# A change to a kernel

A Trainium2 kernel in raw Bass. Each change is traced through the code before it is run; then its result is given, and at the end why.

## The inputs

From the reference program:

~~~python
D_MODEL = 1024
BATCH = 1
SEQ = 512
DEPTH = 1
CHUNK = 64
MIX_WIDTH = D_MODEL
ATTN_WIDTH = MIX_WIDTH // 2
N_HEADS = 8
HEAD_DIM = ATTN_WIDTH // N_HEADS
POOL_WIDTH = MIX_WIDTH - ATTN_WIDTH
POOL_WINDOWS = (2, 4, 8, 16)
N_POOL_GROUPS = len(POOL_WINDOWS)
POOL_GROUP = POOL_WIDTH // N_POOL_GROUPS
IN_WIDTH = 3 * ATTN_WIDTH + N_HEADS + POOL_WIDTH
D_FF = -(-(8 * D_MODEL) // (3 * 256)) * 256
Q_BLOCK = 128
EPS = 1e-6
DEPTH_2 = 2
ROPE_THETA = 500000.0
NORM_EPS = 1e-6
N_MIXERS = 2
DA_HEADS = 8
DA_HEAD_DIM = D_MODEL // (2 * DA_HEADS)
DA_ROT = DA_HEAD_DIM // 4
MLA_HEADS = 16
MLA_Q_RANK = 384
MLA_KV_RANK = 256
MLA_NOPE = 64
MLA_ROPE = 32
MLA_V = 64
FFN_HIDDEN = 2816
CONV_WIDTH = 3
N_DA_LAYERS = (DEPTH_2 + N_MIXERS - 1) // N_MIXERS
N_MLA_LAYERS = DEPTH_2 // N_MIXERS
_drawn_inputs = setup_inputs
def setup_inputs(seed=0):
    out = dict(first_inputs(seed))
    for name, value in second_inputs(seed + 1).items():
        if name != "x":
            out[name + "_2"] = value
    return out
def setup_inputs(seed=0):
    import zlib
    import numpy as np
    out = dict(_drawn_inputs(seed))
    spreads = {}
    factors = {'attn_norm_g_2': 4.182,
     'ffn_norm_g_2': 6.633,
     'da_lam_q1_2': 8.0,
     'da_subln_g_2': 7.915,
     'mla_q_norm_g_2': 21.463,
     'mla_kv_norm_g_2': 23.728,
     'ffn_conv_b_2': 6.418,
     'final_norm_g_2': 32.286}
    for name, (base, spread) in spreads.items():
        noise = np.random.default_rng([zlib.crc32(name.encode()), seed]).standard_normal(out[name].shape)
        drawn = base * np.exp(spread * noise) if base else spread * noise
        out[name] = __import__('jax').numpy.asarray(drawn.astype(out[name].dtype))
    for name, factor in factors.items():
        out[name] = (out[name] * factor).astype(out[name].dtype)
    return out
~~~

## The kernel

This version passes the check below. Parts that the changes do not touch are left out, as marked.

~~~python
from contextlib import ExitStack
import concourse.bass as bass
from concourse import mybir
P = 128
S = 512
D = 1024
SLOT = 1024
FW = 528
EPS = 1e-6
PARTS = (range(0, 4), range(4, 8), range(8, 11))
BIG = float(2.0 ** 100)
F32 = mybir.dt.float32
# ... lines 13 to 27 left out
NT, NFS, NB, NRAW, NSP = 41, 9, 8, 2, 3
STN = 8
# ... lines 30 to 57 left out
        self.kind = kind
        for name, value in fields.items():
            object.__setattr__(self, name, value)
class Group:
    done = turned = two = False
# ... lines 63 to 66 left out
        self.i, self.free, self.ready = i, [], []
class Ring:
# ... lines 69 to 74 left out
    def put(self, s, *done):
        s.free = list(done)
        self.fr.append(s)
# ... lines 78 to 84 left out
def counts(items):
    out = []
    for x in items:
        if isinstance(x, list):
            out += counts(x)
        elif x is not None:
            out.append(x)
    return out
# ... lines 93 to 100 left out
def takes(kind, eng, f):
# ... lines 102 to 107 left out
    if eng == "pe":
# ... lines 109 to 112 left out
        if kind == "gemm_t":
# ... lines 114 to 129 left out
    if eng == "act":
        if kind in ("hi", "square"):
            return act(width_of(f["src"]), 0 if isinstance(f["scale"], float) else 1)
# ... lines 133 to 141 left out
    if eng == "dve":
        if kind == "lo":
            n = width_of(f["src"])
            return dve(n) if f["scale"] is None else 1.45 * dve(n) if f["from_x"] else 1.1 * dve(n)
# ... lines 146 to 159 left out
def build(nc, a, out):
    with ExitStack() as ctx:
# ... lines 162 to 169 left out
        R = sb("R", [P, NT, S], F32R)
        KT = sb("KT", [P, 16, S], F32R)
# ... lines 172 to 175 left out
        CN = sb("CN", [P, C_END], F32)
        VEC = sb("VEC", [P, V_END], F32)
        SM = sb("SM", [P, 672], F32)
        BK = [ctx.enter_context(nc.psum_tensor(f"bk{i}", [P, S], F32)) for i in range(NB)]
# ... lines 180 to 191 left out
        def emit(kind, **fields):
# ... lines 193 to 197 left out
            steps.append(Step(kind, fields))
# ... lines 199 to 204 left out
        def emit(kind, **fields):
# ... lines 206 to 216 left out
                        tiled[0] = kind == "pair"
# ... lines 218 to 220 left out
            steps.append(st)
            return st
        def step(kind, **fields):
            return kind, fields
# ... lines 225 to 233 left out
        def spawn(gen, rank=1):
            serial[0] += 1
            strands.append(Strand(gen, (rank, serial[0])))
            return strands[-1]
        def run():
            while strands:
# ... lines 240 to 250 left out
                for s in strands:
                    if s.next is not None:
                        eng = next(iter(SIGNALS[s.next[0]]))
                        can.append((begins(eng, s.next[1].get("after", ())), eng, s))
# ... lines 255 to 268 left out
        taken = {"gemm": 0, "one": 0}
        cap = {"gemm": NB, "one": 4, "kept": 0}
        def bank(use="one"):
# ... lines 272 to 277 left out
        def put_bank(b, *done):
            taken[b.use] -= 1
            banks.put(b, *done)
# ... lines 281 to 290 left out
        def fill(pair, n=0):
# ... lines 292 to 296 left out
        def ticket():
            t = Group()
            queue.append(t)
            return t
        def fill_by(t, pairs):
            while queue[0] is not t:
                yield None
            for p in pairs:
# ... lines 305 to 309 left out
        def halves(dst_h, dst_l, src, after, scale=None, free=(), from_x=False):
            hi = yield step("hi", dst=dst_h, src=src, scale=1.0 if scale is None else scale, after=counts([*after, *free]))
            lo = yield step("lo", dst=dst_l, src=src, high=dst_h, scale=scale, from_x=from_x, after=[hi.act])
            return lo.dve
        def split_pair(pair, src, after, scale=None, rows=slice(0, P), from_x=False):
            h, l = pair.h, pair.l
            lo = yield from halves(R[rows, h.i, :], R[rows, l.i, :], src, after, scale, h.free + l.free, from_x)
# ... lines 317 to 319 left out
        def chunk(nk, width, *pieces):
            chunks.append((nk, width, pieces))
        def wap(w, r0, nk, c0, cw):
            return w[r0:r0 + nk * P, c0:c0 + cw].rearrange("(t p) c -> p t c", p=P)
        w_in, w_out = a["w_in"][0], a["w_out"][0]
        w_gate, w_up, w_down = a["w_gate"][0], a["w_up"][0], a["w_down"][0]
        qkv, da_o = a["da_w_qkv_2"][0], a["da_w_o_2"][0]
        m_in, uq, ukv, m_o = a["mla_w_in_2"][0], a["mla_w_uq_2"][0], a["mla_w_ukv_2"][0], a["mla_w_o_2"][0]
        up2, dn2 = a["ffn_w_up_2"], a["ffn_w_down_2"]
        def plan_qk(w, g, qo, ko, nks=(2, 2, 2, 2)):
            k = 0
            for n in nks:
                chunk(n, 512, (0, wap(w, k * P, n, qo + g * 256, 256)), (256, wap(w, k * P, n, ko + g * 256, 256)))
                k += n
        def plan_v(w, g, vo, extra):
            if extra:
                for k, n in ((0, 3), (3, 3), (6, 2)):
                    chunk(n, 264, (0, wap(w, k * P, n, vo + g * 256, 256)), (256, wap(w, k * P, n, extra, 8)))
            else:
                for k in (0, 4):
                    chunk(4, 256, (0, wap(w, k * P, 4, vo + g * 256, 256)))
        def plan_rows(w, r0, nk, cs=(0, 512)):
            for c in cs:
                for k in range(0, nk, 2):
                    chunk(2, 512, (0, wap(w, r0 + k * P, 2, c, 512)))
        def plan_last_rows(w, r0):
            for k in (0, 1):
                chunk(1, 1024, (0, wap(w, r0 + k * P, 1, 0, 1024)))
        def plan_ffn(part, pieces, down, kept=False):
            for fb in PARTS[part]:
                for k in range(0, 8, 2):
                    chunk(2, 512, *[(256 * n, wap(w, k * P, 2, o + 256 * fb, 256)) for n, (w, o) in enumerate(pieces)])
            if kept:
                for k in range(0, 2 * len(PARTS[part]), 2):
                    for c in (0, 512):
                        chunk(2, 512, (0, wap(down, PARTS[part][0] * 256 + k * P, 2, c, 512)))
            else:
                plan_rows(down, PARTS[part][0] * 256, 2 * len(PARTS[part]))
        for g in (0, 1):
            plan_qk(w_in, g, 0, 512, (2, 2, 2, 2) if g else (1, 1, 2, 2, 2))
            plan_v(w_in, g, 1024, 1536 if g == 0 else 0)
        for k in range(0, 8, 2):
            chunk(2, 512, (0, wap(w_in, k * P, 2, 1544, 512)))
        plan_rows(w_out, 0, 2)
        plan_rows(w_out, 256, 2, (0,))
        chunk(4, 128, (0, a["w_pool"][0].rearrange("g c d -> c g d")))
        plan_rows(w_out, 256, 2, (512,))
        plan_rows(w_out, 512, 4)
        for part in range(len(PARTS)):
# ... lines 369 to 375 stand in the diff
        for part in range(len(PARTS)):
            plan_ffn(part, ((up2[0], 0), (up2[0], 2816)), dn2[0])
        for k in range(0, 8, 2):
            chunk(2, 384, (0, wap(m_in, k * P, 2, 0, 384)))
        for k, n in ((0, 3), (3, 3), (6, 2)):
            chunk(n, 288, (0, wap(m_in, k * P, n, 384, 288)))
        for g in range(4):
            chunk(2, 384, (0, wap(uq, 0, 2, g * 384, 384)))
            chunk(1, 384, (0, wap(uq, 256, 1, g * 384, 384)))
            chunk(2, 512, (0, wap(ukv, 0, 2, g * 512, 512)))
            if g == 2:
                plan_rows(m_o, 0, 2)
        for g in (1, 2):
            plan_rows(m_o, g * 256, 2)
        plan_last_rows(m_o, 768)
        for part in range(len(PARTS)):
            plan_ffn(part, ((up2[1], 0), (up2[1], 2816)), dn2[1], part == len(PARTS) - 1)
        landed, lands, w_split, w_low, w_used = [], {}, {}, {}, {}
        kept = len(chunks) - 2 * len(PARTS[-1])
        def home(n):
# ... lines 396 to 398 left out
            pairs = [KT[:, 2 * q:2 * q + 2, :].rearrange("p a c -> p (a c)") for q in range(8)]
            pairs += [PT[:, x, y * SLOT:y * SLOT + SLOT] for x in (0, 1) for y in (0, 1)]
            return pairs[j], pairs[len(PARTS[-1]) * 2 + j]
        raw_cnt = [0] * NRAW
        for n, (nk, width, pieces) in enumerate(chunks):
            raw_cnt[n % NRAW] += 16 * len(pieces)
            landed.append(raw_cnt[n % NRAW])
# ... lines 406 to 434 left out
        def gemm_f(X, nk_total, nm, evict, m0=0):
            bk, k = [None] * nm, 0
            while k < nk_total:
                n, nk, split = yield from weights()
                xs = [X[k + j] for j in range(nk)]
                while any(x.ready is None for x in xs):
# ... lines 441 to 451 left out
        def gemm_t(X, nk_total, width, evict):
            bk, k = [None] * 4, 0
            while k < nk_total:
                n, nk, split = yield from weights()
                xs = [X[k + j] for j in range(nk)]
                while any(x.ready is None for x in xs):
                    yield None
                for t in range(4):
                    if bk[t] is None:
                        bk[t] = yield from bank("gemm")
                    st = yield step("gemm_t", n=n, t=t, bank=bk[t].i, width=width, xs=[(x.h.i, x.l.i) for x in xs], start=k == 0,
                                    stop=k + nk == nk_total, after=counts([split, *[x.ready for x in xs], *(bk[t].free if k == 0 else [])]))
                    if t == 3:
                        w_used[n] = st.pe
                    if k + nk == nk_total:
                        spawn(evict(t, bk[t], st.pe))
                k += nk
# ... lines 469 to 477 left out
        class Norm:
            rooted = spread = b = None
            shut, uses, squared, late = False, 0, None, False
            def __init__(self, g=0, split=True, cols=None, sq_cols=None, bc=True, inv_d=1.0 / D, scaled=False):
# ... lines 482 to 485 left out
                self.X = [Pair() for _ in range(8)] if split else []
# ... lines 487 to 493 left out
            def make(self, f):
                yield from fill(self.X[f])
                sc = self.cols[:, f:f + 1] if self.cols is not None else col(self.g + f)
                yield from split_pair(self.X[f], XT[:, f, :], x_done[f], sc, from_x=True)
            def square(self, f, which):
                sc = 1.0 if which == 0 else self.sq_cols[:, f:f + 1]
                while self.late and any(x.ready is None for x in self.X):
                    yield None
                s = yield from fslot()
                sq = yield step("square", dst=FS[:, s.i, 0:S], src=XT[:, f, :], scale=sc, after=counts([x_done[f], s.free]))
# ... lines 504 to 515 left out
            def total(self):
# ... lines 517 to 526 left out
                o, rooted = yield from root(BK[bk.i][:, 0:4], 4, r.inv_d, [st.pe])
                if n == 2:
                    q = small(8)
                    st = yield step("both_in", q=q, r=o, x=BK[bk.i][:, 4:8], after=[rooted])
                    put_bank(bk, st.dve)
# ... lines 532 to 534 left out
                    r.rooted = st.dve
                else:
                    put_bank(bk, rooted)
                    r.r = r.r1 = o
                    if r.scaled:
                        r.r8 = small(4)
                        st = yield step("eighth", dst=r.r8, src=o, after=[rooted])
                        rooted = st.dve
                    r.rooted = rooted
# ... lines 544 to 546 left out
                st = yield step("over", bank=bk.i, r=r.r1, after=counts([bk.free, r.rooted]))
# ... lines 548 to 551 left out
                put_bank(bk, st.act)
# ... lines 553 to 560 left out
            def free_x(self, *done):
                for pair in self.X:
                    drop(pair, *done)
        x_done = [[] for _ in range(8)]
        def add_x(nxt=None):
            def ev(m, bk, done):
                st = yield step("add", m=m, bank=bk.i, after=counts([done, x_done[m]]))
                x_done[m] = [st.dve]
                put_bank(bk, st.dve)
# ... lines 570 to 572 left out
        def residual(O, nk, nxt=None):
            for c in (0, 1):
                yield from gemm_f(O, nk, 4, add_x(nxt), m0=4 * c)
            for pair in O:
                drop(pair, newest_use())
        def last_residual(O, nxt):
            ws, add = [], add_x(nxt)
            for ms in (range(6), range(6, 8)):
                bk = {}
                for k in (0, 1):
                    if len(ws) == k:
                        ws.append((yield from weights()))
                    n, _, split = ws[k]
                    while O[k].ready is None:
                        yield None
                    for m in ms:
                        if k == 0:
                            bk[m] = yield from bank("gemm")
                        st = yield step("gemm_f", n=n, m=m, bank=bk[m].i, xs=[(O[k].h.i, O[k].l.i)], start=k == 0, stop=k == 1,
                                        after=counts([split, O[k].ready, *(bk[m].free if k == 0 else [])]))
# ... lines 593 to 596 left out
            for pair in O:
# ... lines 598 to 616 left out
        N = Norm(g=V_N1)
        flags = Group()
        flags.consts = flags.vec = flags.conv = False
        def warm():
# ... lines 621 to 625 left out
            put_bank(b, st.pe)
        def x_in(f):
# ... lines 628 to 631 left out
            if f < 4:
                tok_free.append(turned.pe)
# ... lines 634 to 638 left out
            yield from fill(N.X[f])
            cut = yield from split_pair(N.X[f], BK[b.i][:, :], [turned.pe], col(V_N1 + f))
            spawn(x_copy(f, b, cut))
        def x_copy(f, b, cut):
            st = yield step("x_copy_a" if f % 2 else "x_copy_v", f=f, bank=b.i, after=[cut])
            x_done[f] = [st.act if f % 2 else st.dve]
            put_bank(b, *x_done[f])
            cap["one"] = 4
            N.feed(f, made=True)
        def vectors(lo, hi):
            b = yield from bank()
            st = yield step("vec", bank=b.i, src=FS[0:hi, stg[0].i, 0:P], lo=lo, hi=hi, after=counts([b.free, (s_n1 if lo == 0 else s_st, 16 if lo == 0 else 128)]))
            put_bank(b, st.act)
            flags.vec = True
        def constants():
            while any(x.ready is None for x in N.X):
# ... lines 655 to 661 left out
            put_bank(b, st.act)
# ... lines 663 to 666 left out
        cap["one"] = 3
# ... lines 668 to 676 left out
        def turn_heads(c0, width, n, after, ups, put):
            b = yield from bank()
            st = yield step("heads", bank=b.i, c0=c0 + n * width, width=width, after=counts([b.free, after]))
            ups.append(st.pe)
            done = yield from put(n, BK[b.i], st.pe)
            put_bank(b, *done)
# ... lines 683 to 703 left out
        def paired(groups, kind, lag, bundles):
            gated = kind == "fg"
            pairs = [(G, h) for G in groups for h in (0, 1)]
            heads = [(n, c) for n in range(len(pairs)) for c in ((0, 1) if gated else (0,))]
            order = [(n, spec) for n in range(len(pairs)) for spec in bundles]
# ... lines 709 to 711 left out
            def key_rows(n):
                G, h = pairs[n]
# ... lines 714 to 716 left out
                st = yield step("key_row", dst=R[:, ck.i, :], src=G.ck, pair=G.p0 + h, after=counts([ck.free, G.ck_done]))
                ck.ready = [st.act]
                G.ckh[h] = ck
            def bundle(m):
                n, spec = order[m]
                G, h = pairs[n]
# ... lines 723 to 728 left out
                q, kidx, parts, bs = G.Q[h], G.kbase + 4 * h, [], []
                for group in spec:
                    two = []
                    for c in (0, 1):
                        b = yield from bank()
                        two.append(b)
                    bs.append(two)
                    o = 0
                    for i in group:
                        parts.append((i, o, [b.i for b in two]))
                        o += (i + 1) * P
                gate, more = (None, []) if ck is None else ((G.cq.i, ck.i), [ck.ready, G.cq.ready])
                st = yield step("pair", parts=parts, q=(q.h.i, q.l.i), kidx=kidx, gate=gate,
                                after=counts([*[b.free for two in bs for b in two], q.ready, kready[kidx], *more]))
# ... lines 743 to 750 left out
                for group, two in zip(spec, bs):
                    for c, b in enumerate(two):
                        spawn(one_bank(n, group, c, b, st.pe))
            def one_bank(n, group, c, b, scored):
# ... lines 755 to 766 left out
                put_bank(b, ex.act)
            def softmax_two(n, i):
                G, h = pairs[n]
                u, nk = 4 * n + i, (i + 1) * P
                while any(x not in state.units or None in state.units[x].p_done for x in range(u - i, u + 1)):
# ... lines 772 to 792 left out
            def turn_p(place, head, i, p, done):
# ... lines 794 to 804 left out
                put_bank(b, lo)
                state.halves[head, i] = lo
            def values(head):
                n, c = heads[head]
                G, h = pairs[n]
                while state.headed < head or any((head, i) not in state.halves for i in range(4)) or G.vready is None:
                    yield None
                odd, pair = head % 2, G.O[h]
# ... lines 813 to 815 left out
                ready = counts([b.free, [state.halves[head, i] for i in range(4)], G.vready])
                if G.two:
                    st = yield step("value_two", bank=b.i, odd=odd, vs=two_columns(G, 2 * h + c), after=ready)
                else:
                    vs = [(G.V[j // 2].h.i, G.V[j // 2].l.i, (j % 2) * 256 + h * P) for j in range(4)]
# ... lines 821 to 824 left out
                if not G.left:
# ... lines 826 to 828 left out
                    for v in G.V:
# ... lines 830 to 834 left out
            for n in range(len(pairs)):
# ... lines 836 to 849 left out
        def two_columns(G, head):
            return [((G.V[j // 2].h, G.V[j // 2].l)[j % 2].i, head * P) for j in range(4)]
        def half_out(G, pair, odd, b, done):
            rows = slice(64 * odd, 64 * odd + 64)
            h, l = R[rows, pair.h.i, :], R[rows, pair.l.i, :]
            s = yield from fslot()
            rest = FS[64:128, s.i, 0:S]
            hi = yield step("hi", dst=h, src=BK[b.i][0:64, :], scale=1.0, after=counts([done, pair.h.free, pair.l.free]))
            st = yield step("o_rest", dst=rest, src=BK[b.i][0:64, :], high=h, after=counts([hi.act, s.free]))
            st = yield step("o_both", dst=l, src=BK[b.i][64:128, :], rest=rest, after=[st.dve])
            lo = st.dve
            put_bank(b, lo)
            fsl.put(s, lo)
            pair.half.append(lo)
# ... lines 864 to 867 left out
        def normed_out(G, pair, b, done, ez, squared_z):
            ev, sq = (yield from fslot()), (yield from fslot())
            squared = yield step("o_sq", dst=FS[:, sq.i, 0:S], bank=b.i, after=counts([done, sq.free]))
            copied = yield step("o_copy", dst=FS[:, ev.i, 0:S], bank=b.i, scale=G.subg, after=counts([done, ev.free]))
            put_bank(b, squared.act, copied.act)
# ... lines 873 to 877 left out
            put_bank(b2, st.dve)
            r, rooted = yield from root_of(v, 4, st.dve)
            b3 = yield from bank()
            st = yield step("over", bank=b3.i, r=r, after=counts([b3.free, rooted]))
            t1 = yield step("o_scale", dst=FS[:, ev.i, 0:S], bank=b3.i, after=[st.pe, copied.act])
            put_bank(b3, t1.dve)
# ... lines 884 to 887 left out
        def attention(groups, lag):
# ... lines 889 to 894 left out
            def unit(u):
                G, h, i = units[u]
                nk, o, two = (i + 1) * P, u % STN * 8, u // 8
                while (state.scored < u or u > state.turned + lag or not (G.turned and flags.consts and h < G.heads)
                       or two > 1 and two - 2 not in state.inverse):
                    yield None
                nm, z = ST[:, o:o + 1], zs[two % 2][:, u % 8:u % 8 + 1]
                b = yield from bank()
                q, kidx = G.Q[h], G.kbase + 2 * h
# ... lines 904 to 910 left out
                ex = yield step("exp", dst=FS[:, p.i, 0:nk], src=BK[b.i][:, 0:nk], bias=nm, z=z,
                                after=counts([mx.dve, p.free, state.inverse.get(two - 2)]))
                exped[u] = ex.act
                put_bank(b, ex.act)
# ... lines 915 to 925 left out
                put_bank(b, lo)
                state.halves[u] = lo
            def inverse(two):
                mine = range(8 * two, 8 * two + 8)
                while any(u not in exped for u in mine) or two > 1 and two - 2 not in state.wide:
                    yield None
                before = state.wide[two - 2][1] if two > 1 else None
                st = yield step("z_inverse", z=zs[two % 2], rz=rzs[two % 2], after=counts([[exped[u] for u in mine], before]))
                state.inverse[two] = st.dve
                s = yield from fslot()
                st = yield step("z_wide", dst=FS[:, s.i, 0:S], rz=rzs[two % 2], after=counts([st.dve, s.free]))
                state.wide[two] = (s, st.pool)
            def values(n):
                G, h, _ = units[4 * n]
                us = range(4 * n, 4 * n + 4)
                while state.headed < n or any(u not in state.halves for u in us) or G.vready is None:
                    yield None
                odd, pair, two = h % 2, G.O[h // 2], n // 2
                b = yield from bank()
                st = yield step("value_two", bank=b.i, odd=odd, vs=two_columns(G, h), after=counts([b.free, [state.halves[u] for u in us], G.vready]))
                ptfree[odd] = [st.pe]
                state.headed = n + 1
                if h == 3:
# ... lines 949 to 951 left out
                    for v in G.V:
# ... lines 953 to 958 left out
                both = yield step("o_sum", dst=FS[rows, s.i, 0:S], src=BK[b.i][0:64, :], after=[low.act])
                put_bank(b, both.dve)
                state.summed[n] = both.dve
                if not odd:
                    return
                while n - 1 not in state.summed or two not in state.wide or pair.h is None:
                    yield None
                b = yield from bank()
                wide, widened = state.wide[two]
# ... lines 968 to 970 left out
                put_bank(b, st.dve)
# ... lines 972 to 983 left out
        def evict_v(G, t, src, done, r, view):
            while G.V[t // 2].h is None:
                yield None
            h, l = G.V[t // 2].h, G.V[t // 2].l
            if G.two:
                own = (h, l)[t % 2]
                sides = R[:, own.i, :].rearrange("p (h x c) -> p h x c", x=2, c=64)
                dh, dl, free = sides[:, :, 0, :], sides[:, :, 1, :], own.free
                src = src if view else src.rearrange("p (h c) -> p h c", c=64)
            else:
                o, free = (t % 2) * 256, h.free + l.free
                dh, dl = R[:, h.i, o:o + 256], R[:, l.i, o:o + 256]
                if view:
                    dh, dl = (d.rearrange("p (h c) -> p h c", c=64) for d in (dh, dl))
            lo = yield from halves(dh, dl, src, [done], r[:, t:t + 1], free)
            G.vr.append(lo)
            if len(G.vr) == 4:
                G.vready = G.vr
            return lo
        def new_group(G, nq):
            G.kbase = 8 * (kset[0] % 2)
            kset[0] += 1
            G.Q, G.V, G.O = [Pair() for _ in range(nq)], [Pair(), Pair()], [Pair(), Pair()]
            G.vready, G.vr, G.toks, G.cut, G.ups, G.split, G.valued = None, [], [], [], [], 0, False
            for p in G.O:
                p.half = []
        def in_line(*lists):
            for pairs in lists:
# ... lines 1012 to 1019 stand in the diff
                    yield None
                s = yield from fslot()
                st = yield step("scaled", dst=FS[:, s.i, 0:S], bank=bk.i, bc=N.bc, after=counts([done, N.spread, s.free]))
                N.used(st.dve)
                put_bank(bk, st.dve)
                if m < 2:
                    lo = yield from split_pair(G.Q[m], FS[:, s.i, 0:S], [st.dve], 0.125)
                else:
                    i = G.kbase + 4 * (m - 2)
                    lo = yield from halves(KT[:, i, :], KT[:, i + 1, :], FS[:, s.i, 0:S], [st.dve], None, [kfree[i + x] for x in range(4)])
                    kready[i] = [lo]
                fsl.put(s, lo)
                G.split += 1
                G.turned = G.split == 4
            def ev_qk(t, bk, done):
                free = tok_free if prior is A1 else prior.ups
                while N.rooted is None or len(free) < 4:
                    yield None
                st = yield step("tok_qk", t=t, bank=bk.i, rq=N.r8[:, t:t + 1], rk=N.r[:, t:t + 1],
                                after=counts([done, free, N.rooted]))
                G.toks.append(st.act)
                put_bank(bk, st.act)
# ... lines 1042 to 1054 left out
            def turn_q(n):
                while G.Q[n].h is None:
                    yield None
                yield from turn_heads(0, P, n, G.cut, G.ups, q_tiles(P, G.Q))
                G.split += 1
                G.turned = G.split == 4
            def turn_k(n):
                while before and not before.valued:
                    yield None
                yield from turn_heads(256, P, n, G.cut, G.ups, k_pair(G.kbase))
                G.split += 1
                G.turned = G.split == 4
            if kind == "fg":
                yield from gemm_f(N.X, 8, 4, ev_turned)
            else:
                spawn(turn_in())
                yield from gemm_t(N.X, 8, 512, ev_qk)
            extra = kind == "fg" and g == 0
            def ev_v(t, bk, done):
                while N.rooted is None:
                    yield None
                res = []
                if extra:
                    st = yield step("tok_f", dst=G.flog[:, t * 8:t * 8 + 8], src=BK[bk.i][:, 256:264], r=N.r[:, t:t + 1],
                                    after=counts([done, N.rooted]))
                    res.append(st.act)
# ... lines 1081 to 1089 stand in the diff
        A0.gated = A1.gated = False
        A0.two = A1.two = True
        A0.tflog, A0.flog = [], None
        FG = Group()
        def gates():
            bf = small(8)
            emit("bf_load", dst=bf)
            landing(s_c, 30000.0)
            while any(x.ready is None for x in N.X):
                yield None
            tri = yield from fslot()
            emit("tri_load", dst=FS[:, tri.i, 0:S], after=counts(tri.free))
            landing(s_tri, 40000.0)
            while len(A0.tflog) < 4:
                yield None
            lx = yield from fslot()
            zero = yield step("gate_zero", dst=FS[:, lx.i, 0:S], after=counts(lx.free))
            z, e1 = (small(32) for _ in range(2))
            st = yield step("gate_in", z=z, e1=e1, flog=A0.flog, bf=bf, after=[*A0.tflog, (s_c, 16)])
            st = yield step("gate_exp", e1=e1, after=[st.dve])
            st = yield step("gate_log", dst=FS[:, lx.i, 0:S], z=z, e1=e1, after=[st.act, zero.pool])
# ... lines 1111 to 1115 left out
            put_bank(b, cut)
# ... lines 1117 to 1120 left out
            st = yield step("gate_rows", c=C_GATE, t=t, h=R[:, c.h.i, :], l=R[:, c.l.i, :], dst=R[:, cq.i, :],
                            after=counts([cut, st.pe, cq.free]))
            cq.ready = [st.dve]
            st = yield step("gate_rows", c=C_GATE + 3, t=ckf, h=R[:, c.h.i, :], l=R[:, c.l.i, :], dst=ckf, after=counts(FG.ckf.free))
# ... lines 1125 to 1136 left out
        def ev_pool(N):
            def ev(m, bk, done):
# ... lines 1139 to 1144 left out
                put_bank(bk, st.dve)
# ... lines 1146 to 1177 left out
        def mixed(m, b, done):
            yield from fill(MX[m])
            lo = yield from split_pair(MX[m], BK[b.i][:, :], [done], col(V_PS + m))
            put_bank(b, lo)
# ... lines 1182 to 1184 left out
        def ffn(N, value, nxt):
            for part in range(len(PARTS)):
                Gt = []
                for fb in PARTS[part]:
                    pairs = [Pair(), Pair()]
                    Gt += pairs
                    yield from gemm_f(N.X, 8, 4, value(fb, {}, N, pairs))
# ... lines 1192 to 1214 left out
        def value_plain(fb, keep, N, pairs):
            def ev(m, bk, done):
# ... lines 1217 to 1220 left out
                put_bank(bk, st.dve)
                yield from glu(m, keep, s, st.dve, pairs[m % 2])
            return ev
        def value_conv(layer):
            def value(fb, keep, N, pairs):
                def ev(m, bk, done):
# ... lines 1227 to 1231 left out
                    put_bank(bk, st.dve)
                    st = yield step("tap2", dst=FS[:, s.i, 0:S], src=FS[:, u.i, 0:S], scale=col(ct + 88), bias=col(ct + 132),
# ... lines 1234 to 1237 left out
                    yield from glu(m, keep, s, st.dve, pairs[m % 2])
                return ev
            return value
        Gs = [Group() for _ in range(4)]
        for G in Gs:
# ... lines 1243 to 1250 left out
        def lam_sums():
# ... lines 1252 to 1259 left out
            for G in Gs:
# ... lines 1261 to 1263 left out
        lat.rooted = None
        CX = [Pair() for _ in range(5)]
        Ms = [Group() for _ in range(4)]
        for G in Ms:
            G.two = True
        def ev_lat(NM, c0, width):
            def ev(t, bk, done):
                while NM.rooted is None or len(Gs[3].ups) < 4:
                    yield None
                st = yield step("tok_lat", t=t, c0=c0, width=width, bank=bk.i, r=NM.r[:, t:t + 1],
                                after=counts([done, Gs[3].ups, NM.rooted]))
                lat.toks.append(st.act)
                put_bank(bk, st.act)
            return ev
        def turn_lat(f):
# ... lines 1279 to 1284 left out
            lat.ups.append(st.pe)
            lo = yield from split_pair(CX[f], BK[b.i][:, :], [st.pe], col(V_QN + f))
            put_bank(b, lo)
# ... lines 1288 to 1299 left out
        def latents():
# ... lines 1301 to 1304 left out
            r, rooted = yield from root(ssq[:, 0:8], 8, 1.0 / 384, [st.dve])
            lat.rkv, lat.rqs = r[:, 4:8], rqs
            st = yield step("q_root", dst=rqs, src=r[:, 0:4], after=[rooted])
            lat.rooted = st.dve
        def kpe():
# ... lines 1310 to 1320 left out
            lat.ups.append(st.pe)
# ... lines 1322 to 1325 left out
            put_bank(b, lo)
# ... lines 1327 to 1332 left out
        for G in Ms:
            G.kups = []
        def mla_group(G, g, prior, before):
            new_group(G, 4)
            G.heads, G.turned = 0, True
            G.tq, G.tk, G.qups, G.rope = [], [], [], None
            in_line(G.V, G.O, *[[q] for q in G.Q])
            def free(part):
                while lat.rooted is None or len(lat.ups) < 6 or prior and len(prior.qups if part == "q" else prior.kups) < 4:
                    yield None
                return [lat.ups, lat.squared] if prior is None else prior.qups if part == "q" else prior.kups
            def ev_q(t, bk, done):
                after = yield from free("q")
                st = yield step("tok_q", t=t, bank=bk.i, r=lat.rqs[:, t:t + 1], after=counts([done, after, lat.rooted]))
                G.tq.append(st.act)
                put_bank(bk, st.act)
            def ev_kv(t, bk, done):
                bv = BK[bk.i][:, :].rearrange("p (h c) -> p h c", c=128)
                after = yield from free("k")
                st = yield step("tok_k", t=t, src=bv[:, :, 0:64], r=lat.rkv[:, t:t + 1], after=counts([done, after, lat.rooted]))
                G.tk.append(st.act)
                lo = yield from evict_v(G, t, bv[:, :, 64:128], done, lat.rkv, True)
                put_bank(bk, st.act, lo)
# ... lines 1356 to 1377 left out
            def turn_q(n):
                while G.rope is None or G.Q[n].h is None or len(G.qups) < n or len(G.kups) < n + 1:
                    yield None
                yield from turn_heads(0, 100, n, G.rope, G.qups, q_tiles(100, G.Q))
# ... lines 1382 to 1388 left out
            yield from gemm_t(CX[0:3], 3, 384, ev_q)
            yield from gemm_t(CX[3:5], 2, 512, ev_kv)
            if g == 2:
                yield from till(before)
                yield from residual(before.O, 2)
# ... lines 1394 to 1506 left out
        def block_out(t, bs, xs, gb):
# ... lines 1508 to 1518 left out
            r, rooted = yield from root_of(v, 1, st.dve)
# ... lines 1520 to 1591 left out
        def tensor_program(e):
# ... lines 1593 to 1599 left out
            for st in steps:
# ... lines 1601 to 1625 left out
                elif k == "mix":
# ... lines 1627 to 1629 left out
                    three(BK[st.bank][:, :], wh, wl, R[:, st.x[0], :], R[:, st.x[1], :], True, True).then_inc(on["mix_pe"], 1)
                elif k == "warm":
                    for done in st.after:
                        w.wait_ge(*done)
                    e.matmul(BK[st.bank][:, :], R[:, st.i, 0:P], R[:, st.i, :], start=True, stop=True).then_inc(on["warm_pe"], 1)
# ... lines 1635 to 1640 left out
                elif k == "vec":
                    for done in st.after:
                        w.wait_ge(*done)
                    turn(BK[st.bank][:, 0:st.hi], st.src, CN[0:st.hi, C_ID:C_ID + st.hi]).then_inc(on["vec_pe"], 1)
# ... lines 1645 to 1689 left out
                elif k == "pair":
# ... lines 1691 to 1693 left out
                    for i, o, bs in st.parts:
                        nk, q = (i + 1) * P, slice(i * P, i * P + P)
                        two = [(r, BK[b][:, o:o + nk]) for r, b in zip(sides, bs)]
# ... lines 1697 to 1748 left out
        def vector_program(e):
# ... lines 1750 to 1752 left out
            for st in steps:
                k = st.kind
                if k == "wlo":
                    nk, width, _ = chunks[st.n]
                    r, m = st.n % NRAW, nk * width
                    high, low = home(st.n)
                    for done in st.after:
                        w.wait_ge(*done)
                    e.tensor_tensor(low, RAW[:, r, 0:m], high.bitcast(F32), ALU.subtract).then_inc(on["wlo_dve"], 1)
                elif k == "lo":
                    for done in st.after:
                        w.wait_ge(*done)
                    high = st.high.bitcast(F32)
                    if st.scale is None:
                        e.tensor_tensor(st.dst, st.src, high, ALU.subtract).then_inc(on["lo_dve"], 1)
                    else:
                        times_add(st.dst, st.src, st.scale, high, ALU.mult, ALU.subtract).then_inc(on["lo_dve"], 1)
# ... lines 1770 to 1816 left out
                elif k == "max":
                    for done in st.after:
                        w.wait_ge(*done)
                    e.tensor_reduce(st.dst, st.src, AX.X, ALU.max, negate=True).then_inc(on["max_dve"], 1)
# ... lines 1821 to 1842 left out
                elif k == "o_rest":
                    for done in st.after:
                        w.wait_ge(*done)
                    e.tensor_tensor(st.dst, st.src, st.high.bitcast(F32), ALU.subtract).then_inc(on["o_rest_dve"], 1)
# ... lines 1847 to 1873 left out
                elif k == "gate_rows":
                    for done in st.after:
                        w.wait_ge(*done)
                    high, low, other = (CN[:, st.c + n:st.c + n + 1] for n in range(3))
                    e.tensor_scalar(st.t, st.l.bitcast(F32), low, other, ALU.mult, ALU.add).then_inc(on["gate_rows_dve"], 1)
                    w.wait_ge(on["gate_rows_dve"], st.dve0 + 1)
                    times_add(st.dst, st.h.bitcast(F32), high, st.t, ALU.mult, ALU.add).then_inc(on["gate_rows_dve"], 1)
# ... lines 1881 to 1946 left out
        def scalar_program(e):
# ... lines 1948 to 1954 left out
            for at_step, st in enumerate(steps):
# ... lines 1956 to 1963 left out
                elif k == "hi":
                    for done in st.after:
                        w.wait_ge(*done)
                    e.activation(st.dst, st.src, ACT.Copy, scale=st.scale).then_inc(on["hi_act"], 1)
# ... lines 1968 to 1971 left out
                elif k == "vec":
                    w.wait_ge(*st.pe)
                    e.activation(VEC[:, st.lo:st.hi], BK[st.bank][:, st.lo:st.hi], ACT.Copy).then_inc(on["vec_act"], 1)
# ... lines 1975 to 1983 left out
                elif k == "square":
                    for done in st.after:
                        w.wait_ge(*done)
                    e.activation(st.dst, st.src, ACT.Square, scale=st.scale).then_inc(on["square_act"], 1)
                elif k == "root_exp":
# ... lines 1989 to 1992 left out
                    e.activation(st.y, st.l, ACT.Exp, scale=-0.5).then_inc(on["root_exp_act"], 1)
# ... lines 1994 to 2001 left out
                elif k == "out_root":
                    for done in st.after:
                        w.wait_ge(*done)
                    e.activation(st.dst, st.dst, ACT.Copy, scale=st.r).then_inc(on["out_root_act"], 1)
# ... lines 2006 to 2009 left out
                elif k == "tok_qk":
# ... lines 2011 to 2013 left out
                    e.activation(TOK[:, st.t, 256:512], BK[st.bank][:, 256:512], ACT.Copy, scale=st.rk).then_inc(on["tok_qk_act"], 1)
                elif k == "tok_q":
# ... lines 2016 to 2019 left out
                    e.activation(dst, src, ACT.Copy, scale=st.r).then_inc(on["tok_q_act"], 1)
                elif k == "tok_k":
# ... lines 2022 to 2024 left out
                    e.activation(dst, st.src, ACT.Copy, scale=st.r).then_inc(on["tok_k_act"], 1)
                elif k == "tok_lat":
# ... lines 2027 to 2029 left out
                    e.activation(dst, BK[st.bank][:, 0:st.width], ACT.Copy, scale=st.r).then_inc(on["tok_lat_act"], 1)
                elif k == "tok_f":
                    for done in st.after:
                        w.wait_ge(*done)
                    e.activation(st.dst, st.src, ACT.Copy, scale=st.r).then_inc(on["tok_f_act"], 1)
                elif k == "key_row":
# ... lines 2036 to 2038 left out
                    e.activation(st.dst, st.src, ACT.Copy, scale=sel).then_inc(on["key_row_act"], 1)
                elif k == "exp":
                    for done in st.after:
                        w.wait_ge(*done)
                    e.activation(st.dst, st.src, ACT.Exp, scale=1.0, bias=st.bias, accum_out=st.z).then_inc(on["exp_act"], 1)
# ... lines 2044 to 2047 left out
                elif k == "o_copy":
                    for done in st.after:
                        w.wait_ge(*done)
                    e.activation(st.dst, BK[st.bank][:, :], ACT.Copy, scale=st.scale).then_inc(on["o_copy_act"], 1)
# ... lines 2052 to 2055 left out
                elif k == "gate_exp":
                    for done in st.after:
                        w.wait_ge(*done)
                    e.activation(st.e1, st.e1, ACT.Exp, scale=-1.0).then_inc(on["gate_exp_act"], 1)
# ... lines 2060 to 2067 left out
                elif k == "tap2":
                    for done in st.after:
                        w.wait_ge(*done)
                    e.activation(st.dst, st.src, ACT.Identity, scale=st.scale, bias=st.bias).then_inc(on["tap2_act"], 1)
# ... lines 2072 to 2085 left out
        def gpsimd_program(e):
            w = Engine(e)
            for st in steps:
                k = st.kind
                if k == "blank":
                    e.memset(R[:, st.i, :].bitcast(F32), 1.0).then_inc(on["blank_pool"], 1)
# ... lines 2092 to 2196 left out
~~~

## The check

Each version is built for the chip and then run in the instruction-level simulator with its race detector on. The run must end, and the outputs must be finite and agree with the reference within bounds. A version can fail by a data race, a semaphore race, a deadlock, NaN or inf, wrong values, a read of memory that it has not written, or a refusal by the build. The simulator fills memory that was never written with NaN and refuses most reads of bytes that still belong to an earlier tile.

## Change 1, to the kernel above

~~~diff
--- before.py
+++ after.py
@@ -369,7 +369,9 @@
             plan_ffn(part, ((w_gate, 0), (w_up, 0)), w_down)
         for g in range(4):
             plan_qk(qkv, g, 0, 1024)
-            plan_v(qkv, g, 2048, 0)
+            if g % 2 == 0:
+                for k in range(0, 8, 2):
+                    chunk(2, 512, (0, wap(qkv, k * P, 2, 2048 + g * 256, 512)))
         for g in (0, 1, 2):
             plan_rows(da_o, g * 256, 2)
         plan_last_rows(da_o, 768)
@@ -1012,8 +1014,15 @@
                 t = ticket()
                 spawn(fill_by(t, pairs), 0)
         def qkv_group(G, g, N, kind, spent, prior=None, before=None):
-            new_group(G, 2)
-            in_line(G.Q, G.V, G.O)
+            if kind == "fg":
+                new_group(G, 2)
+                in_line(G.Q, G.V, G.O)
+            elif g % 2 == 0:
+                new_group(G, 2)
+                new_group(Gs[g + 1], 2)
+                in_line(G.Q, G.V, Gs[g + 1].V, G.O)
+            else:
+                in_line(G.Q, G.O)
             def ev_turned(m, bk, done):
                 yield from N.use()
                 while m > 1 and before and not before.valued or m < 2 and G.Q[m].h is None:
@@ -1081,9 +1090,18 @@
                     G.tflog.append(st.act)
                 lo = yield from evict_v(G, t, BK[bk.i][:, 0:256], done, N.r, False)
                 put_bank(bk, lo, *res)
+            def ev_v_two(t, bk, done):
+                while N.rooted is None:
+                    yield None
+                one = yield from evict_v(G, t, BK[bk.i][:, 0:256], done, N.r, False)
+                two = yield from evict_v(Gs[g + 1], t, BK[bk.i][:, 256:512], done, N.r, False)
+                put_bank(bk, one, two)
             if extra:
                 G.flog, G.tflog = small(32), []
-            yield from gemm_t(N.X, 8, 264 if extra else 256, ev_v)
+            if kind == "fg":
+                yield from gemm_t(N.X, 8, 264 if extra else 256, ev_v)
+            elif g % 2 == 0:
+                yield from gemm_t(N.X, 8, 512, ev_v_two)
             if spent:
                 N.free_x(newest_use())
         A0, A1 = Group(), Group()
~~~

### Trace

1. The diff by hunk.
- Plan hunk: `plan_v(qkv, g, 2048, 0)` (two chunks of 4x256 per group) becomes, for even g, four chunks `chunk(2, 512, ...)` from column `2048 + g * 256`. It touches RAW slots, the split weight slots and the load semaphores.
- Head of `qkv_group`: "fg" keeps its form. Even g calls `new_group` on G and on `Gs[g + 1]` and queues Q, V, the next group's V, then O. Odd g queues only Q and O. It touches R tiles, `kbase`, `kset` and the tickets.
- Tail: a new `ev_v_two` evicts columns 0:256 of a bank into `G.V` and 256:512 into `Gs[g + 1].V`. Even g runs a 512-wide `gemm_t`, and odd g runs none.

2. Do the chunks match their consumers? Plan for g=0: `plan_qk` gives four chunks (2,2,2,2), then four V chunks. Consumer: `gemm_t(N.X, 8, 512, ev_qk)` takes 2+2+2+2 k-tiles, then `gemm_t(N.X, 8, 512, ev_v_two)` takes another 2+2+2+2. For g=1 there are four qk chunks and one gemm. g=2 and g=3 repeat this. A chunk holds 2*512 = 1024 elements, equal to `SLOT`. Columns are 2048..2560 for g=0 and 2560..3072 for g=2, inside a V section that starts at 2048 and is 1024 wide. The total is 4*4 + 2*4 = 24 chunks, against 4*(4+2) = 24 before, so `kept` and the later slot parities do not move. Each new chunk has one piece, and `raw_cnt` adds 16 per piece. The weights agree.

3. Is the matmul output legal? Width 512 in fp32 is 2048 bytes, exactly one PSUM bank, the same shape as the qk gemm. Legal.

4. Do group fields survive? `new_group(Gs[1], 2)` runs at g=0 and is not repeated at g=1, so V and `vr` stay as filled. `kset` advances G0, G1, G2, G3 in the same order, so `kbase` alternates as before. `Gs[3].ups = []` is set earlier, but it gains entries only from turns, so `len(Gs[3].ups) < 4` still waits properly. `G.two` for Gs is False by default in `class Group`; lines left out may set it. Either layout in `evict_v` takes 256 source columns: `src.rearrange("p (h c) -> p h c", c=64)` gives h=4 from `BK[bk.i][:, 256:512]`. Fields and shapes hold.

5. Do the R tiles suffice? NT is 41. N.X holds 16. G0 takes Q 4, V 4, V1 4, O 4, giving 32. G1 adds Q 4 and O 4, giving 40. G2's Q must wait for G0's Q or V to be dropped. With O0 and O1 (8) and Q1, V1 (8) still held, Q2 brings the total to 36 and V2 to 40. V3 then needs tiles that G1's attention returns, and its tickets (Q1, O1) are already served. For G3: 16 + O0..O2 12 + V3 4 = 32, then Q3 36 and O3 40, once Q2 and V2 are gone. Every peak is 40, so the tile order alone has no cycle.

6. Could banks close a cycle? The V gemm of g=2 leaves four banks with `ev_v_two`, which waits in `while G.V[t // 2].h is None` for V3, hence for G1's attention. The main strand could then start G3's qk gemm, which wants four more. Printed `cap = {"gemm": NB, ...}` would allow eight, starving G1's scores. The body of `bank` (lines 272 to 277), later settings of `cap` and the caller's gates are left out. The old V2 eviction likewise waited for tiles from G0. A deadlock is possible but not shown by printed lines.

7. How is one bank read inside `ev_v_two`? The first call runs `halves` with `hi = yield step("hi", ..., after=counts([*after, *free]))`, where after is `[done]`. This is a ScalarE activation reading columns 0:256 of BK[bk.i]. Then `lo = yield step("lo", ..., after=[hi.act])` is a VectorE operation reading the same columns and subtracting `high`. The strand resumes when the step is emitted, not when it completes, and `evict_v` returns `lo.dve`, a count.
The second call emits another "hi". Its source is columns 256:512 of the same bank, and its waits are `[done]` and the free counts of V1's tile. `one` appears nowhere in that list. It goes only into `put_bank(bk, one, two)`, which guards the next owner of the bank.

8. Trip g=0, t=0, with numbers. PE completes the gemm at count d. ACT: hi_one waits d and reads 0:256. DVE: lo_one waits hi_one's count and reads 0:256. ACT: hi_two waits d, already met, and reads 256:512. Nothing orders lo_one against hi_two, and both become ready when hi_one ends. lo_two waits only for hi_two. DVE is in order, so lo_one and lo_two do not meet each other. Trips t=1, 2 and 3 have the same pair, each in its own bank. g=2 repeats all four, for eight such pairs in total.

9. Are disjoint columns enough? The Trainium skill's PSUM page says they are not: two different engines touching one bank and quadrant at once collide, ScalarE read against VectorE read included, even on disjoint columns, and the guard must be by bank and quadrant. Both operands span all 128 partitions, so all four quadrants are shared.

10. Might another wait order them by accident? The scalar program for "hi" loops over `st.after` and issues. An ACT step of another strand between the two could wait on a later DVE count, but nothing places one there for all eight trips. V1's tile free counts date from earlier owners, before lo_one exists. The printed neighbours name such an order explicitly: `o_rest` waits for `hi.act`, and `x_copy` waits `[cut]`. In `ev_v`, `tok_f` and "hi" both read on ACT, and only the single "lo" follows, on `hi.act`. `ev_kv` has the same form. The old eviction therefore had no ACT read left to overlap its DVE read. The new one does.

11. Other hazards in the eviction: the R writes go to different tiles or columns and wait for `free`. `G.vready` collects four lo counts per group, so value matmuls wait for them. `put_bank` receives both lo counts, which cover both hi reads. With `spent` at an odd last g, `N.free_x(newest_use())` follows G3's qk gemm, after every read of X by the V gemms. These close.

12. Weighing. The numerics, chunk order, tile totals and reuse guards hold. The bank cycle in step 6 rests on unseen lines. The unordered pair of ACT "hi" for the second group and DVE "lo" for the first, on one bank, follows from printed waits and arises at the first merged V eviction. The forecast is that the race detector reports a PSUM bank conflict, with a deadlock as the lesser possibility.

Verdict before the run: it fails with a data race (chance of passing: 14 in 100).

### Result

The version failed with a data race.

~~~text
PsumBankConflict: PSUM bank conflict (core 0): Activation READ(bk3) and the earlier DVE READ(bk3) both use PSUM bank 3, partitions 0-31, and nothing orders them: the earlier instruction is DVE instruction #529 and engine Activation is only synchronized with DVE instructions through #520.
Prior Instruction I-11818 : DVE TensorScalarPtr wait:S[hi_act]>=119 out=[dt.float32r@R_set+8704:[[20992, 128], [1, 256]]] in=[dt.float32@bk3_set:[[512, 128], [1, 256]], dt.float32@SM_set+301:[[672, 128], [1, 1]], dt.float32@R_set+8192:[[20992, 128], [1, 256]]] op0=AluOpType.mult reverse0=False op1=AluOpType.subtract reverse1=False apply_transpose=False is_tensor_scalar_addr=False is_scalar_tensor_tensor=True is_tensor_tensor_scan=False negate_second_output=False  update:S[lo_dve]++1
Current Instruction I-15306 : ACT Activation out=[dt.float32r@R_set+10240:[[20992, 128], [1, 256]]] in=[dt.float32@bk3_set+256:[[512, 128], [1, 256]], 0, dt.float32@SM_set+301:[[672, 128], [1, 1]], 0] func=ActivationFunctionType.Copy  update:S[hi_act]++1
~~~

## Trying a fix

Step 8 found this. DVE I-11818, #529, is the first group's "lo" on bk3; ACT I-15306 is the second group's "hi" at bk3+256, synchronized only through #520. The second `evict_v` must wait for `one`; placed in its `done`, that covers all eight trips.

~~~diff
--- before.py
+++ after.py
@@ -1095,5 +1095,5 @@
                     yield None
                 one = yield from evict_v(G, t, BK[bk.i][:, 0:256], done, N.r, False)
-                two = yield from evict_v(Gs[g + 1], t, BK[bk.i][:, 256:512], done, N.r, False)
+                two = yield from evict_v(Gs[g + 1], t, BK[bk.i][:, 256:512], [done, one], N.r, False)
                 put_bank(bk, one, two)
             if extra:
~~~

`counts` flattens the nested list, so the second "hi" waits for the matmul and for the first "lo". Each bank is then read in the order ACT, DVE, ACT, DVE. `one` is emitted before its waiter, so this wait closes no cycle. The failing version already reached the simulator, yet the added wait can reorder the strands, and a fault later than bank 3's could still show. Passing is likely. Chance of passing: 86 in 100.

The patched version passed the check.

The patched version passed, so the added wait closes the reported conflict and no later fault shows in the check; it was not run on a chip. The patch cures the fault: the second "hi" now follows the first "lo" in all eight evictions. It gives up the overlap of those two reads on one bank, which is not allowed, and keeps the merged V gemm.

## Why change 1 failed

The deciding rule is in the message and in the Trainium skill's PSUM page: two engines must not use one bank and quadrant at once, reads and disjoint columns included. Before the change `ev_v` emitted one "lo" per bank, after every ScalarE read, so no ScalarE read was left to meet it. A chip would be harmed if the reads overlapped: that page measured error 1004 and mostly wrong data for colliding reads.

The trace in hindsight. The forecast was right, and steps 7 to 9 decided it. Rechecked: 4*4 + 2*4 = 24 chunks against 4*(4+2) = 24; R peaks of 40 against NT = 41; eight pairs, four at g=0 and four at g=2. The message reports one of them; whether the free counts of V3's tiles already order the pairs at g=2 rests on left-out lines.

Step 6 rested on the left-out body of `bank` and left a deadlock open. The patched version still waits for both groups' V tiles in `evict_v` and ran to the end, so that deadlock does not occur there. Step 4 left the layout open. The message's high half `R_set+8192` and low half `R_set+8704`, 256 contiguous columns each, show the non-`two` branch.

To carry over. When an eviction of one PSUM bank is split over ScalarE and VectorE, check that waits order, one way or the other, every two accesses by different engines to the same bank and quadrant, reads included. Here the second ScalarE read can wait for the first VectorE read, or the first VectorE read can wait for both ScalarE reads; disjoint columns of the bank give no protection.
